# A change to a kernel

A Trainium2 kernel in raw Bass. Each change is traced through the code before it is run; then its result is given, and at the end why.

## The inputs

From the reference program:

~~~python
D_MODEL = 1024
BATCH = 1
SEQ = 512
DEPTH = 2
N_MEM = 256
D_MIX = D_MODEL
D_DIFF = D_MIX // 2
N_DIFF_HEADS = 4
DIFF_V_DIM = D_DIFF // N_DIFF_HEADS
DIFF_QK_DIM = DIFF_V_DIM // 2
ROPE_DIM = DIFF_QK_DIM // 4
ROPE_THETA = 500000.0
D_GMLP = D_MIX - D_DIFF
N_GMLP_GROUPS = 4
GMLP_GROUP_DIM = D_GMLP // N_GMLP_GROUPS
CHUNK = 128
Q_BLOCK = 128
N_CROSS_HEADS = 4
CROSS_HEAD_DIM = D_MODEL // N_CROSS_HEADS
D_FF = ((8 * D_MODEL // 3 + 255) // 256) * 256
D_IN = 3 * D_DIFF + 2 * D_GMLP
NORM_EPS = 1e-6
NEG_INF = -1e30
kernel_name = 'hybrid_diffattn_gmlp_macaron'
_drawn_inputs = setup_inputs
def setup_inputs(seed: int = 0) -> dict:
    key = jax.random.key(seed)
    ks = jax.random.split(key, 32)
    f32 = jnp.float32
    def nrm(k, shape, fan_in):
        return jax.random.normal(k, shape, f32) * (fan_in ** -0.5)
    def gain(k, shape):
        return 1.0 + 0.02 * jax.random.normal(k, shape, f32)
    L = DEPTH
    return {
        'x': jax.random.normal(ks[0], (BATCH, SEQ, D_MODEL), f32),
        'mem': jax.random.normal(ks[1], (BATCH, N_MEM, D_MODEL), f32),
        'positions': jnp.broadcast_to(jnp.arange(SEQ, dtype=jnp.int32)[None, :], (BATCH, SEQ)),
        'ffn1_norm': gain(ks[2], (L, D_MODEL)),
        'ffn1_wgu': nrm(ks[3], (L, D_MODEL, 2 * D_FF), D_MODEL),
        'ffn1_wd': nrm(ks[4], (L, D_FF, D_MODEL), D_FF),
        'mix_norm': gain(ks[5], (L, D_MODEL)),
        'w_in': nrm(ks[6], (L, D_MODEL, D_IN), D_MODEL),
        'lam_q1': 0.1 * jax.random.normal(ks[7], (L, DIFF_QK_DIM), f32),
        'lam_k1': 0.1 * jax.random.normal(ks[8], (L, DIFF_QK_DIM), f32),
        'lam_q2': 0.1 * jax.random.normal(ks[9], (L, DIFF_QK_DIM), f32),
        'lam_k2': 0.1 * jax.random.normal(ks[10], (L, DIFF_QK_DIM), f32),
        'subln': gain(ks[11], (L, DIFF_V_DIM)),
        'gmlp_ln_g': gain(ks[12], (L, N_GMLP_GROUPS, GMLP_GROUP_DIM)),
        'gmlp_ln_b': 0.02 * jax.random.normal(ks[13], (L, N_GMLP_GROUPS, GMLP_GROUP_DIM), f32),
        'gmlp_ws': nrm(ks[14], (L, N_GMLP_GROUPS, CHUNK, CHUNK), CHUNK),
        'gmlp_bs': gain(ks[15], (L, N_GMLP_GROUPS, CHUNK)),
        'w_out': nrm(ks[16], (L, D_MIX, D_MODEL), D_MIX),
        'cross_norm': gain(ks[17], (L, D_MODEL)),
        'mem_norm': gain(ks[18], (L, D_MODEL)),
        'cross_wq': nrm(ks[19], (L, D_MODEL, D_MODEL), D_MODEL),
        'cross_wkv': nrm(ks[20], (L, D_MODEL, 2 * D_MODEL), D_MODEL),
        'cross_wo': nrm(ks[21], (L, D_MODEL, D_MODEL), D_MODEL),
        'ffn2_norm': gain(ks[22], (L, D_MODEL)),
        'ffn2_wgu': nrm(ks[23], (L, D_MODEL, 2 * D_FF), D_MODEL),
        'ffn2_wd': nrm(ks[24], (L, D_FF, D_MODEL), D_FF),
        'final_norm': gain(ks[25], (D_MODEL,)),
    }
def setup_inputs(seed=0):
    import zlib
    import numpy as np
    out = dict(_drawn_inputs(seed))
    spreads = {}
    factors = {'ffn1_norm': 4.313,
     'lam_q2': 5.189,
     'subln': 4.606,
     'gmlp_ln_g': 8.0,
     'gmlp_ln_b': 8.0,
     'gmlp_bs': 5.954,
     'cross_norm': 8.0,
     'mem_norm': 8.0,
     'ffn2_norm': 6.488,
     'final_norm': 2.816}
    for name, (base, spread) in spreads.items():
        noise = np.random.default_rng([zlib.crc32(name.encode()), seed]).standard_normal(out[name].shape)
        drawn = base * np.exp(spread * noise) if base else spread * noise
        out[name] = __import__('jax').numpy.asarray(drawn.astype(out[name].dtype))
    for name, factor in factors.items():
        out[name] = (out[name] * factor).astype(out[name].dtype)
    return out
~~~

## The kernel

This version passes the check below. Parts that the changes do not touch are left out, as marked.

~~~python
import math
from contextlib import ExitStack
import numpy as np
import concourse.bass as bass
from concourse import mybir
P = 128
D = 1024
S = 512
M = 256
LAYERS = 2
FF = 2816
KT = D // P
ST = S // P
# ... lines 14 to 18 left out
EPS = 1e-6
QK_SCALE = 64.0 ** -0.5
# ... lines 21 to 36 left out
STAGES = 4
BULK = 168 * 128
G_FFN1, G_FINAL, G_MIX, G_CROSS, G_FFN2, G_MEM, G_SUBLN = 0, 16, 24, 40, 56, 72, 88
HS = S // 2
FAST = 18
WHOLE = HT - FAST
CHUNKS = 8
# ... lines 44 to 46 left out
def chunk_tiles(c):
    return [2 * c, 2 * c + 1] if c < 2 else [3 * c - 2, 3 * c - 1, 3 * c]
# ... lines 49 to 60 left out
def hid_slot(t):
    return t % 5
# ... lines 63 to 74 left out
def macaron_kernel(nc, x, mem, positions, ffn1_norm, ffn1_wgu, ffn1_wd, mix_norm, w_in,
# ... lines 76 to 86 left out
    with ctx:
# ... lines 88 to 99 left out
        ones = sb("ones", [P, 8])
        gains = sb("gains", [P, 90])
        rope = sb("rope", [P, ST, 2, 2 * HALF])
        rtok = sb("rtok", [P, ST])
        msq = sb("msq", [P, ST])
        xsq = sb("xsq", [P, ST])
        m_half = sb("m_half", [P, 16])
# ... lines 107 to 144 left out
        sumsq = sb("sumsq", [P, S])
        tmp = sb("tmp", [P, 3, S])
# ... lines 147 to 151 left out
        sums = sb("sums", [P, 4, S], f32, sumsq_at)
# ... lines 153 to 158 left out
        wn_hi = sb("wn_hi", [P, 1536], f32r, sh + 52 * K1 + 64)
        wn_lo = sb("wn_lo", [P, 1536], f32r, sh + 58 * K1 + 192)
        hid_hi = sb("hid_hi", [P, 5, S], f32r, sh + 32 * K1)
        hid_lo = sb("hid_lo", [P, 5, S], f32r, sh + 42 * K1)
# ... lines 163 to 165 left out
        more_hi = sb("more_hi", [P, 2, 1536], f32r, sh + 64 * K1 + 192)
        more_lo = sb("more_lo", [P, 2, 1536], f32r, sh + 76 * K1 + 192)
# ... lines 168 to 205 left out
        scaled = sb("scaled", [P, KT, S], f32, hn_at)
        x_in = sb("x_in", [P, ST, D], f32, sh)
        rows = sb("rows", [90, P], f32, sh + 28 * K1)
        lam_in = sb("lam_in", [P, 4, LAYERS * 64], f32, sh + 29 * K1)
        lam_pr = sb("lam_pr", [P, 2, LAYERS, 64], f32, sh + 31 * K1)
# ... lines 211 to 218 stand in the diff
        gains_loaded = sem("gains_loaded")
        half_rounded = sem("half_rounded")
        pos_loaded = sem("pos_loaded")
        lam_loaded = sem("lam_loaded")
# ... lines 223 to 242 left out
        h_ready = sem("h_ready")
        hn_rounded = sem("hn_rounded")
        hn_ready = sem("hn_ready")
        sq_ready = sem("sq_ready")
        v_done = sem("v_done")
        sum_ready = sem("sum_ready")
        stat_done = sem("stat_done")
        ms_ready = sem("ms_ready")
        r_ready = sem("r_ready")
# ... lines 252 to 264 left out
        second_forms = sem("second_forms")
# ... lines 266 to 272 left out
        u0_read = sem("u0_read")
# ... lines 274 to 283 left out
        wn_ready = sem("wn_ready")
        d_done = sem("d_done")
        d_read = sem("d_read")
        hid_rounded = sem("hid_rounded")
        hid_ready = sem("hid_ready")
# ... lines 289 to 347 left out
        fin_turned = sem("fin_turned")
        fin_ready = sem("fin_ready")
        fin_ready_v = sem("fin_ready_v")
        out_stored = sem("out_stored")
        CHAIN = ST * 4 + 2 * ST + ST + 16 * 3 + HEADS * 2 + 1 + 2 * HEADS
        def unit_no(L, u, i=0, per=2):
            return L * UNITS + u + per * i
        def used(L, u, i=0, per=2):
            return unit_no(L, u, i, per) + 3
        def tile_no(L, stage, m):
            return KT + (L * STAGES + stage) * KT + m + 1
        def hn_no(L, stage, t):
            return (L * STAGES + stage) * KT + t + 1
        def sum_no(L, stage, m):
            return (L * STAGES + stage) * 9 + m + 2
        def hid_no(F, t):
            return F * HT + t + 1
        def whole_no(F, i):
            return F * WHOLE + i + 1
        def fast_no(F, q):
            return F * FAST + q + 1
        def step_no(F, q, n):
            return (F * FAST + q) * 3 + n
        def d_no(F, c, m):
            return (F * CHUNKS + c) * KT + m + 1
        def d_read_no(F, c, m):
            return (F * (CHUNKS - 1) + c) * KT + m + 1
        def wn_no(F, n):
            return F * 16 + n
        def wn_rounded_no(F, n):
            return F * 32 + n
        def down_bank(c, m):
# ... lines 380 to 385 stand in the diff
            return (0, 512, 1024, 0)[p] if tiles == 2 else (p % 2) * 768
        def piece(w, spare, c, p):
            tiles = len(chunk_tiles(c))
            if (c, p) == (0, 3):
                return spare[:, 4, :].rearrange("p (t c) -> p t c", c=256)
            a = quarter_at(p, tiles)
            return w[:, a:a + tiles * 256].rearrange("p (t c) -> p t c", c=256)
        def raw_quarter(u, p, tiles):
            b = (p % 2) * 256
            return raw[:, u % 2, 0:tiles * 512].rearrange("p (t c) -> p t c", c=512)[:, :, b:b + 256]
# ... lines 396 to 403 left out
        def _(sp):
            def load(L, u, i, per, parts):
                assert len(parts) == 2
                sp.wait_ge(w_split, unit_no(L, u, i, per) + 1)
                for (a, k, c, src) in parts:
                    dst = raw[:, u % 2, a:a + k * c].rearrange("p (k c) -> p k c", c=c)
                    sp.dma_start(dst, src.rearrange("o (k p) c -> (o p) k c", p=P))\
                      .then_inc(w_loaded[u % 2], 16)
            def first_load():
                for n in range(4):
                    for g in range(2):
                        c = g * 1024 + n * 256
                        dst = raw[:, 0, c:c + 256].rearrange("p (k c) -> p k c", c=P)
                        src = ffn1_wgu[0, n * 256:(n + 1) * 256, g * FF:g * FF + P]
                        sp.dma_start(dst, src.rearrange("(k p) c -> p k c", p=P)).then_inc(first_loaded[n], 16)
            def load_down(L, u, tiles, half, wd):
                sp.wait_ge(w_split, unit_no(L, u) + 1)
                n = len(tiles)
                dst = raw[:, u % 2, 0:n * 512].rearrange("p (t c) -> p t c", c=512)
                for a, b in ((0, n - 1), (n - 1, n)):
                    src = wd[L, (tiles[0] + a) * P:(tiles[0] + b) * P, half * 512:(half + 1) * 512]
                    sp.dma_start(dst[:, a:b, :], src.rearrange("(t p) c -> p t c", p=P)).then_inc(w_loaded[u % 2], 16)
            def ffn_loads(L, up, wgu, wd):
                F = 2 * L + (up == UP2)
                for kind, i in FFN_ORDER:
                    if kind == "S":
# ... lines 430 to 433 left out
                        col = fast_tile(i) * P
# ... lines 435 to 441 left out
                    elif kind == "N":
                        col = i * P
# ... lines 444 to 471 left out
            for n in range(2):
                for c in range(2):
                    for t in (2 * n, 2 * n + 1):
                        sp.wait_ge(fin_ready if t % 2 == 0 else fin_ready_v, 2 * n + c + 1)
# ... lines 476 to 479 left out
        def _(pool):
            pool.memset(ident[:, :], 0.0).then_inc(setup_pool, 1)
            pool.memset(ones[:, :], 1.0).then_inc(setup_pool, 1)
            pool.memset(mask[:, :], 0.0).then_inc(setup_pool, 1)
            pool.memset(m_half[:, :], -0.5).then_inc(setup_pool, 1)
# ... lines 485 to 489 left out
            def clear_sum(first_sum):
                pool.memset(sumsq[:, :], 0.0).then_inc(sum_ready, 1)
            def add_square(sq_no, before, m2):
                pool.wait_ge(sq_ready, sq_no)
                pool.wait_ge(sum_ready, before)
                pool.tensor_tensor(out=sumsq[:, :], in0=sumsq[:, :], in1=tmp[:, m2, :], op=ALU.add)\
                    .then_inc(sum_ready, 1)
            def inverse_rms(n):
                pool.wait_ge(ms_ready, n)
                pool.tensor_tensor(out=rtok[:, :], in0=msq[:, :], in1=m_half[:, 0:ST], op=ALU.pow)\
                    .then_inc(r_ready, 1)
            def stage_sums(L, stage, stats_before):
                if L * 4 + stats_before > 1:
                    pool.wait_ge(stat_done, L * 4 + stats_before - 1)
                if stage in (0, 3):
# ... lines 505 to 512 stand in the diff
                inverse_rms(L * 4 + 2)
                pool.wait_ge(small_loaded, L * 64 + 64)
                pool.affine_select(out=wsr[:, :, :], in_=wsr[:, :, :], compare_op=ALU.is_ge, fill=0.0,
                                   base=0, pattern=[[0, HEADS], [-1, P]], channel_multiplier=1)\
                    .then_inc(ws_masked, 1)
                pool.wait_ge(var_ready, L + 1)
                pool.tensor_tensor(out=rstd[:, :, :], in0=vareps[:, :, :],
                                   in1=m_half[:, :].rearrange("p (a b) -> p a b", b=HEADS), op=ALU.pow)\
                    .then_inc(rstd_ready, 1)
                pool.wait_ge(mem_ms_ready, L + 1)
                pool.tensor_tensor(out=mss[:, 2, :], in0=mss[:, 1, :], in1=m_half[:, 0:MT], op=ALU.pow)\
                    .then_inc(mem_r_ready, 1)
                for hd in range(HEADS):
                    pool.wait_ge(oms_ready, L * 4 + hd + 1)
                    pool.tensor_tensor(out=rh[:, :], in0=msh[:, :], in1=m_half[:, 0:ST], op=ALU.pow)\
                        .then_inc(rh_powered, 1)
                    pool.wait_ge(rh_powered, L * 4 + hd + 1)
                    pool.tensor_tensor(out=rh[:, :], in0=rh[:, :], in1=rs[:, hd, 0, :], op=ALU.mult)\
                        .then_inc(rh_ready, 1)
                stage_sums(L, 1, 2)
# ... lines 533 to 540 stand in the diff
                act.dma_start(dst, src).then_inc(gains_loaded, 16)
            act.dma_start(rows[G_FFN1:G_FFN1 + LAYERS * KT, :], ffn1_norm.rearrange("l (t p) -> (l t) p", p=P))\
               .then_inc(ffn1_gain_loaded, 16)
            for col, g in ((G_MIX, mix_norm), (G_CROSS, cross_norm), (G_FFN2, ffn2_norm),
                           (G_MEM, mem_norm)):
                load_gains(rows[col:col + LAYERS * KT, :], g.rearrange("l (t p) -> (l t) p", p=P))
            load_gains(rows[G_FINAL:G_FINAL + KT, :], final_norm.rearrange("(t p) -> t p", p=P))
            load_gains(rows[G_SUBLN:G_SUBLN + LAYERS, :], subln)
            act.dma_start(pos_i[:, :], positions[0].rearrange("(t p) -> t p", p=P)).then_inc(pos_loaded, 16)
            for n, v in enumerate([lam_q1, lam_k1, lam_q2, lam_k2]):
                act.dma_start(lam_in[:, n, :], v.rearrange("l d -> (l d)").unsqueeze(0).to_broadcast([P, LAYERS * 64]))\
                   .then_inc(lam_loaded, 16)
            def round_unit(L, u, i=0, per=2):
# ... lines 554 to 557 left out
                act.activation(w_hi[:, s, :], raw[:, s, :], ACT.Copy).then_inc(w_rounded, 1)
            def round_tile(no, m, gcol):
                act.wait_ge(h_ready, no)
                act.activation(hn_hi[:, slice(m, m + 1), :], h[:, slice(m, m + 1), :], ACT.Copy,
                               scale=gains[:, slice(gcol, gcol + 1)]).then_inc(hn_rounded, 1)
            def square_tile(m, b, sum_before):
                if sum_before > 0:
                    act.wait_ge(sum_ready, sum_before)
                act.activation(tmp[:, b:b + 1, :], h[:, slice(m, m + 1), :], ACT.Square).then_inc(sq_ready, 1)
            def copy_rb(n, bank):
                act.wait_ge(rb_done, n)
                act.activation(rb[:, :], ps[:, bank, :], ACT.Copy).then_inc(rb_ready, 1)
# ... lines 570 to 612 left out
            def ffn(L, f, up, stage, rb_no, gain, next_gain, next_unit):
# ... lines 614 to 620 left out
                def pair_scaled(k):
                    if k >= 2:
                        act.wait_ge(t_made, F * 12 + 3 * (k - 1))
                    for b in range(2):
                        last = act.activation(tb[:, k % 2, b, :], h[:, k + 4 * b, :], ACT.Copy,
                                              scale=gains[:, gain + k + 4 * b:gain + k + 4 * b + 1])
# ... lines 627 to 777 left out
                final = (L, f) == (LAYERS - 1, 1)
                fast_hid(FAST - 2)
                copy_c(FAST - 1)
                down_round(CHUNKS - 1, 0)
                u = wait_raw("DB", CHUNKS - 1)
                act.wait_ge(second_product, step_no(F, FAST - 2, 3))
                act.activation(more_hi[:, 0, :], raw[:, u % 2, 0:1536], ACT.Copy).then_inc(w_rounded, FFN_UNITS - 3)
# ... lines 785 to 790 stand in the diff
                    if n:
                        act.wait_ge(s_split, fast_no(F, FAST - 1))
                    else:
# ... lines 794 to 811 stand in the diff
                act.wait_ge(hn_ready, hn_no(L, 1, KT - 1))
                for t in range(MT):
                    act.dma_start(mem_in[:, t, :], mem[0, t * P:(t + 1) * P, :]).then_inc(mem_loaded, 16)
                act.dma_start(wsr[:, :, :], gmlp_ws[slice(L, L + 1)].rearrange("o g t s -> (o t) g s")).then_inc(small_loaded, 16)
                def load_vector(dst, src):
                    act.dma_start(dst[:, :], src[slice(L, L + 1)].rearrange("o g c -> o (g c)").to_broadcast([P, HEADS * P]))\
# ... lines 818 to 821 left out
                act.wait_ge(stat_done, L * 4 + 1)
# ... lines 823 to 825 left out
                act.wait_ge(r_ready, L * 4 + 2)
# ... lines 827 to 864 left out
                def round_turned(n, dst):
                    act.wait_ge(qk_turned, L * 8 + n + 1)
                    t = n % ST
                    act.activation(dst[:, :, t * P:(t + 1) * P],
                                   ps[:, t, :].rearrange("p (g c) -> p g c", c=P), ACT.Copy,
                                   scale=QK_SCALE if n < ST else 1.0).then_inc(qkT_rounded, 1)
# ... lines 871 to 883 left out
                def round_mg(half):
                    act.wait_ge(mem_turned, L * 2 + half + 1)
                    for n in range(4):
                        m = 4 * half + n
                        act.activation(mg_hi[:, m, :], ps[:, 4 + n // 2, (n % 2) * M:(n % 2 + 1) * M], ACT.Copy,
                                       scale=gains[:, slice(L * KT + G_MEM + m, L * KT + G_MEM + m + 1)]).then_inc(mg_rounded, 1)
# ... lines 890 to 968 left out
                def round_qc(hd):
                    b = hd % 2
                    act.wait_ge(w_used, used(L, WQ + hd))
                    act.activation(qc_hi[:, b, :, :], ps[:, 4 + 2 * b:6 + 2 * b, :], ACT.Copy).then_inc(qc_rounded, 1)
# ... lines 973 to 988 left out
                for hd in range(HEADS):
# ... lines 990 to 992 left out
                    act.activation(wc_hi[:, :, :], ps[:, 2:4, :], ACT.Copy).then_inc(wc_rounded, 1)
# ... lines 994 to 998 left out
                        round_unit(L, CO)
                    act.wait_ge(cpv_done, L * 4 + hd + 1)
                    act.activation(o_hi[:, 2 * hd:2 * hd + 2, :], ps[:, 2:4, :], ACT.Copy).then_inc(o_rounded, 1)
                    if hd == 0:
# ... lines 1003 to 1014 stand in the diff
                s = u % 2
                dve.wait_ge(w_rounded, unit_no(L, u, i, per) + 1)
                z = 2048
                dve.tensor_tensor(out=w_lo[:, s, 0:z], in0=raw[:, s, 0:z], in1=w_hi[:, s, 0:z].bitcast(f32),
                                  op=ALU.subtract).then_inc(w_split, 1)
            def split_half(L, u, half):
                s = u % 2
                if half == 0:
# ... lines 1023 to 1029 left out
            def add_tile(products, m, bank, factor):
                dve.wait_ge(w_used, products)
                dve.scalar_tensor_tensor(out=h[:, slice(m, m + 1), :], in0=ps[:, bank:bank + 1, :], scalar=factor,
                                         in1=h[:, slice(m, m + 1), :], op0=ALU.mult, op1=ALU.add).then_inc(h_ready, 1)
            def low_tile(no, m, gcol):
                dve.wait_ge(hn_rounded, no)
                dve.scalar_tensor_tensor(out=hn_lo[:, slice(m, m + 1), :], in0=h[:, slice(m, m + 1), :],
                                         scalar=gains[:, slice(gcol, gcol + 1)],
                                         in1=hn_hi[:, slice(m, m + 1), :].bitcast(f32),
                                         op0=ALU.mult, op1=ALU.subtract).then_inc(hn_ready, 1)
            def mean_square(n, bank, col=0):
                dve.wait_ge(stat_done, n - 1)
                dve.tensor_scalar(msq[:, :], ps[:, bank, col:col + ST], 1.0 / D, EPS, ALU.mult, ALU.add)\
                   .then_inc(ms_ready, 1)
# ... lines 1044 to 1120 left out
            def ffn(L, f, up, stage, stat_no, next_gain, next_unit):
                F = 2 * L + f
                base = unit_no(L, up)
                final = (L, f) == (LAYERS - 1, 1)
                def pair_made(k):
                    dve.wait_ge(t_scaled, F * 4 + k + 1)
                    no = F * 12 + 3 * k
# ... lines 1128 to 1201 left out
                def form_sums(q):
# ... lines 1203 to 1205 left out
                    no = 3 * (fast_no(F, q) - 1)
# ... lines 1207 to 1252 left out
                def add_last(m):
                    dve.wait_ge(d_done, d_no(F, CHUNKS - 1, m))
                    dve.wait_ge(d_read, d_read_no(F, CHUNKS - 2, m))
                    dve.scalar_tensor_tensor(out=h[:, m, :], in0=ps[:, down_bank(CHUNKS - 1, m), :], scalar=0.5,
                                             in1=h[:, m, :], op0=ALU.mult, op1=ALU.add).then_inc(h_ready, 1)
# ... lines 1258 to 1420 left out
                down_split(CHUNKS - 1, 0)
                dve.wait_ge(w_rounded, base + FFN_UNITS)
                u = up + FFN_UNITS - 1
                dve.tensor_tensor(out=more_lo[:, 0, :], in0=raw[:, u % 2, 0:1536], in1=more_hi[:, 0, :].bitcast(f32),
                                  op=ALU.subtract)
                gate1(FAST - 1)
                up0(FAST - 1)
                fast_scale(FAST - 1)
                fast_product_(FAST - 1)
                add_gap(FAST, 2)
# ... lines 1431 to 1449 stand in the diff
                after_add(0)
                after_add(1)
                add_last(4)
                split_unit(L, next_unit)
                for m in range(5, KT):
                    add_last(m)
                    after_add(m - 3)
# ... lines 1457 to 1462 left out
            for L in range(0, LAYERS):
# ... lines 1464 to 1483 left out
                dve.tensor_scalar(vareps[:, :, :], mv[:, :, :, 1], EPS, None, ALU.add).then_inc(var_ready, 1)
                dve.wait_ge(mem_sq_ready, L * 2 + 2)
                dve.tensor_scalar(mss[:, 1, :], mss[:, 0, :], 1.0 / D, EPS, ALU.mult, ALU.add).then_inc(mem_ms_ready, 1)
# ... lines 1487 to 1726 left out
                                      in1=o_hi[:, 2 * hd:2 * hd + 2, :].bitcast(f32), op=ALU.subtract)\
                       .then_inc(o_ready, 1)
                    if hd == 0:
                        low_qc(3)
# ... lines 1731 to 1743 stand in the diff
                pe.matmul(dst, a_hi, b_hi, start=start, stop=False)
                pe.matmul(dst, a_hi, b_lo, start=False, stop=False)
                return pe.matmul(dst, a_lo, b_hi, start=False, stop=stop)
            def wait_unit(L, u, i=0, per=2):
# ... lines 1748 to 1750 left out
            def token_sums(sum_no_, bank):
                pe.wait_ge(sum_ready, sum_no_)
# ... lines 1753 to 1755 left out
                last.then_inc(stat_done, 1)
            def broadcast(values, bank, done_sem):
# ... lines 1758 to 1766 left out
            for n in range(2 * ST):
# ... lines 1768 to 1770 left out
                if n == 6:
                    pe.wait_ge(h_ready, 2)
# ... lines 1773 to 1784 left out
            def fin_turn(t, m):
                return pe.transpose(ps[:, FIN_BANK[t] + m // 4, (m % 4) * P:(m % 4 + 1) * P],
                                    scaled[:, m, t * P:(t + 1) * P], ident[:, :])
            def ffn(L, f, up, stage):
# ... lines 1789 to 1791 left out
                final = (L, f) == (LAYERS - 1, 1)
                def wait_split(kind, i):
                    pe.wait_ge(w_split, base + FFN_AT[kind, i] + 3)
# ... lines 1795 to 1845 left out
                def down_halves(bank, t, weights, first, stop):
                    b = hid_slot(t)
                    w_h, w_l = weights
                    for n, (w, src) in enumerate(((w_h, hid_hi), (w_h, hid_lo), (w_l, hid_hi))):
                        for half in range(2):
                            c = slice(half * HS, (half + 1) * HS)
                            opens = first and n == 0 and half == 0
                            last = pe.matmul(ps[:, bank, c], w, src[:, b, c], start=opens, stop=stop and n == 2,
                                             skip_group_check=half == 1)
# ... lines 1855 to 1872 left out
                def gap(n, g):
                    c, gaps = gap_products(n)
                    tiles = chunk_tiles(c)
                    for m, t in gaps[g]:
                        p = m // 2
                        if t == 0:
# ... lines 1879 to 1884 left out
                            else:
                                pe.wait_ge(d_read, d_read_no(F, c - 1, m + 6))
                            if m % 2 == 0:
                                if p % 2 == 0:
                                    pe.wait_ge(wn_ready, wn_no(F, 2 + 2 * c + p // 2))
                                else:
                                    wait_split("DA" if p == 1 else "DB", c)
                        if m == 0:
                            pe.wait_ge(hid_ready, hid_no(F, tiles[t]))
# ... lines 1894 to 1896 left out
                        if t == len(tiles) - 1:
                            last.then_inc(d_done, 1)
                def last_chunk():
                    c = CHUNKS - 1
                    tiles = chunk_tiles(c)
                    def one(m, n):
                        if m < 4:
                            a = (m // 2) * 768 + n * 256 + (m % 2) * P
                            weights = wn_hi[:, a:a + P], wn_lo[:, a:a + P]
                        else:
                            a = n * 512 + (m % 4) * P
                            weights = more_hi[:, 0, a:a + P], more_lo[:, 0, a:a + P]
                        return down_tile(down_bank(c, m), tiles[n], weights, n == 0, n == 2)
                    pe.wait_ge(wn_ready, wn_no(F, 2 + 2 * c))
                    pe.wait_ge(u0_read, fast_no(F, FAST - 3))
                    for n in range(2):
                        pe.wait_ge(hid_ready, hid_no(F, tiles[n]))
                        for m in range(2):
                            one(m, n)
                    wait_split("DA", c)
                    for m in (2, 3):
                        pe.wait_ge(d_read, d_read_no(F, c - 1, m + 4))
                        for n in range(2):
                            one(m, n)
                    pe.wait_ge(hid_ready, hid_no(F, tiles[2]))
                    for m in range(4):
                        one(m, 2).then_inc(d_done, 1)
                    for m in range(4, KT):
# ... lines 1925 to 1945 stand in the diff
                        b_hi, b_lo = src(k)
                        pe.matmul(dst, a_hi, b_hi, start=start and k == 0, stop=False, skip_group_check=not start)
                        pe.matmul(dst, a_hi, b_lo, start=False, stop=False, skip_group_check=not start)
                        last = pe.matmul(dst, a_lo, b_hi, start=False, stop=k == 3, skip_group_check=not start)
                    return last
                def fast_step(q, *parts):
                    b = q % 2
                    X, W, Y = ps[:, pair(q), 0:HS], ps[:, pair(q) + 1, 0:HS], ps[:, pair(q) + 1, HS:S]
                    form, more = (form_hi, form_lo), (more_hi[:, b, :], more_lo[:, b, :])
# ... lines 1955 to 1958 left out
                    if 1 in parts:
                        pe.wait_ge(first_forms, 2 * fast_no(F, q) - 1)
                        if q >= 3:
                            pe.wait_ge(x_read, fast_no(F, q - 3))
                            pe.wait_ge(u0_read, fast_no(F, q - 3))
                        elif q == 0:
                            pe.wait_ge(n_read, whole_no(F, 2))
                        else:
                            pe.wait_ge(d_read, d_read_no(F, 0, 5) if q == 1 else d_read_no(F, 1, 1))
                        fast_part(X, 0, form, block(0, 0), True)
                        fast_part(Y, 512, form, block(1, 0), True).then_inc(first_product, 1)
                    if 2 in parts:
                        pe.wait_ge(first_forms, 2 * fast_no(F, q))
                        pe.wait_ge(g0_read, fast_no(F, q))
# ... lines 1973 to 1977 left out
                    if 4 in parts:
                        pe.wait_ge(second_forms, fast_no(F, q))
                        pe.wait_ge(b_copied, fast_no(F, q))
                        fast_part(X, 512, more, mixed(0), False).then_inc(second_product, 1)
                    if 5 in parts:
                        pe.wait_ge(c_copied, fast_no(F, q))
                        fast_part(X, 0, more, block(1, 1), False).then_inc(second_product, 1)
                    if 6 in parts:
                        pe.wait_ge(s_split, fast_no(F, q))
                        pe.wait_ge(u1_read, fast_no(F, q))
# ... lines 1988 to 1999 left out
                for n in range(FAST + 1):
# ... lines 2001 to 2004 left out
                    gap(n, 0)
                    if n < FAST:
                        fast_step(n, 2, 3)
                    gap(n, 1)
# ... lines 2009 to 2015 stand in the diff
                    for t in range(ST):
                        last = pe.matmul(ps[:, 3, t:t + 1], tmp[:, 0, t * P:(t + 1) * P], ones[:, 0:1],
                                         start=True, stop=True)
                    last.then_inc(ostat_done, 1)
# ... lines 2020 to 2022 left out
            def token_unit(L, u, s, bank, n_tok, src_hi, src_lo, stage=None, wait=None, tile_done=None):
                wait_unit(L, u)
                for k4 in range(4):
                    k = 4 * s + k4
                    if stage is not None:
                        pe.wait_ge(hn_ready, hn_no(L, stage, k))
# ... lines 2029 to 2047 left out
            for L in range(0, LAYERS):
# ... lines 2049 to 2052 left out
                def after_ms(t):
                    if t == 3:
                        pe.wait_ge(ms_ready, L * 4 + 2)
# ... lines 2056 to 2124 left out
                def attn_out(t, ks):
                    last = feature_unit(L, WO + t, 4 + 2 * t, ks, cat_tile, first=ks[0] == 4, last_part=ks[-1] == 3,
                                        before=lambda k: pe.wait_ge(attn_ready, L * 4 + k + 1) if k < 4 else None)
# ... lines 2128 to 2152 left out
                def cross_kv(s):
# ... lines 2154 to 2160 left out
                    for k in range(KT):
                        dst = ps[:, kv_bank(n), c * M:(c + 1) * M]
# ... lines 2163 to 2219 left out
                def queries(hd, ks=range(KT)):
# ... lines 2221 to 2224 left out
                    last = feature_unit(L, WQ + hd, 4 + 2 * (hd % 2), ks, hn_tile,
                                        first=ks[0] == 0, last_part=ks[-1] == KT - 1,
                                        before=(lambda k: pe.wait_ge(hn_ready, hn_no(L, 2, k))) if hd == 0 else None)
# ... lines 2228 to 2259 left out
                def cross_out(t, ks):
# ... lines 2261 to 2263 left out
                    last = feature_unit(L, CO + t, 4 + 2 * t, ks, lambda k: (o_hi[:, k, :], o_lo[:, k, :]),
                                        first=ks[0] == 0, last_part=ks[-1] == 7,
                                        before=lambda k: pe.wait_ge(o_ready, L * 4 + k // 2 + 1))
# ... lines 2267 to 2293 left out
                cross_out(1, [4, 5, 6, 7])
                for t in range(2, 4):
                    wait_unit(L, CO + t)
                    pe.wait_ge(h_ready, tile_no(L, 2, 2 * t - 3))
# ... lines 2298 to 2328 stand in the diff
def kernel(**inputs):
    import numpy as _np
    import concourse.bacc as _bacc
    from concourse import mybir as _mybir
# ... lines 2333 to 2343 left out
~~~

## The check

Each version is built for the chip and then run in the instruction-level simulator with its race detector on. The run must end, and the outputs must be finite and agree with the reference within bounds. A version can fail by a data race, a semaphore race, a deadlock, NaN or inf, wrong values, a read of memory that it has not written, or a refusal by the build. The simulator fills memory that was never written with NaN and refuses most reads of bytes that still belong to an earlier tile.

## Change 1, to the kernel above

~~~diff
--- before.py
+++ after.py
@@ -211,8 +211,9 @@
         pos_i = sb("pos_i", [ST, P], i32, sh + 33 * K1)
         pos_f = sb("pos_f", [ST, P], f32, sh + 34 * K1)
         o_sb = sb("o_sb", [P, ST, D], f32, sh + 16 * K1)
-        FIN_BANK = (0, 2, 4, 6)
-        STAT_BANK, STAT_COL = FIN_BANK[2] + 1, 3 * P
+        FIN_BANK = (0, 2, 0, 2)
+        STAT_BANK, STAT_COL = FIN_BANK[0] + 1, 3 * P
+        token_half = [slice(half * HS, (half + 1) * HS) for half in range(2)]
         ps = ctx.enter_context(nc.psum_tensor("ps", [P, 8, 512], f32))
         x_loaded = [sem(f"x_loaded{t}") for t in range(ST)]
         ffn1_gain_loaded = sem("ffn1_gain_loaded")
@@ -380,6 +381,10 @@
             if c in (0, CHUNKS - 1):
                 return 4 * (c > 0) + m % 4
             return 2 + m if c == 1 and m < 2 else 6 + m % 2
+        def final_place(m, half):
+            if half == 0 and m >= 4:
+                return m - 4, 0
+            return 4 + m % 4, half * HS if m < 4 else 0
         def pair(q):
             return 2 * ((q + 2) % 3)
         def quarter_at(p, tiles):
@@ -505,8 +510,26 @@
                     pool.wait_ge(second_forms, fast_no(2 * L + stage // 3, FAST - 1))
                 clear_sum(0)
                 for m in range(KT):
-                    if (L, stage, m) != (LAYERS - 1, 3, KT - 1):
-                        add_square(tile_no(L, stage, m) - KT, sum_no(L, stage, m) - 1, m % 2)
+                    add_square(tile_no(L, stage, m) - KT, sum_no(L, stage, m) - 1, m % 2)
+            def final_sums(L):
+                before = sum_no(L, 3, -1)
+                def invert(half):
+                    c = slice(2 * half, 2 * half + 2)
+                    pool.wait_ge(ms_ready, LAYERS * 4 + 1 + half)
+                    pool.tensor_tensor(out=rtok[:, c], in0=msq[:, c], in1=m_half[:, 0:2], op=ALU.pow).then_inc(r_ready, 1)
+                pool.wait_ge(stat_done, L * 4 + 3)
+                pool.wait_ge(second_forms, fast_no(2 * L + 1, FAST - 1))
+                clear_sum(0)
+                for half in range(2):
+                    c = token_half[half]
+                    for m in range(KT - 1):
+                        pool.wait_ge(sq_ready, tile_no(L, 3, m) - KT + half * KT)
+                        pool.wait_ge(sum_ready, before + half * (KT - 1) + m)
+                        pool.tensor_tensor(out=sumsq[:, c], in0=sumsq[:, c], in1=tmp[:, m % 2, c], op=ALU.add)\
+                            .then_inc(sum_ready, 1)
+                        if half and m == 0:
+                            invert(0)
+                invert(1)
             for L in range(0, LAYERS):
                 inverse_rms(L * 4 + 1)
                 stage_sums(L, 0, 1)
@@ -533,8 +556,10 @@
                 inverse_rms(L * 4 + 3)
                 stage_sums(L, 2, 3)
                 inverse_rms(L * 4 + 4)
-                stage_sums(L, 3, 4)
-            inverse_rms(LAYERS * 4 + 1)
+                if L < LAYERS - 1:
+                    stage_sums(L, 3, 4)
+                else:
+                    final_sums(L)
         @block.scalar
         def _(act):
             def load_gains(dst, src):
@@ -785,6 +810,13 @@
                 fast_silu_(FAST - 1)
                 down_round(CHUNKS - 1, 1)
                 fast_hid(FAST - 1)
+                def out_copy(half):
+                    t = 2 * half
+                    act.wait_ge(r_ready, LAYERS * 4 + 1 + half)
+                    act.wait_ge(fin_turned, half + 1)
+                    for c in range(2):
+                        act.activation(o_sb[:, t, c * 512:(c + 1) * 512], ps[:, FIN_BANK[t] + c, :],
+                                       ACT.Copy, scale=rtok[:, t:t + 1]).then_inc(fin_ready, 1)
                 def round_next(n):
                     u = next_unit + n
                     act.wait_ge(w_loaded[n], 32 * (L * (UNITS // 2) + u // 2 + 1))
@@ -794,18 +826,26 @@
                         act.wait_ge(first_product, step_no(F, FAST - 1, 3))
                     act.activation(w_hi[:, n, :], raw[:, n, :], ACT.Copy).then_inc(w_rounded, 1)
                 act.wait_ge(second_forms, fast_no(F, FAST - 1))
+                if final:
+                    for half in range(2):
+                        c = token_half[half]
+                        for m in range(KT):
+                            act.wait_ge(h_ready, tile_no(L, stage, m) + half * KT)
+                            if m >= 2 or not half:
+                                act.wait_ge(sum_ready, sum_no(L, stage, m) - 2 + half * (KT - 1))
+                            act.activation(tmp[:, m % 2, c], h[:, m, c], ACT.Square).then_inc(sq_ready, 1)
+                            if half and m == 4:
+                                out_copy(0)
+                    out_copy(1)
+                    return
                 for m in range(KT):
-                    if m == 2 and not final:
+                    if m == 2:
                         round_next(0)
-                    if m == 4 and not final and f == 0:
+                    if m == 4 and f == 0:
                         round_next(1)
-                    no = tile_no(L, stage, m)
-                    if final:
-                        act.wait_ge(h_ready, no)
-                    else:
-                        round_tile(no, m, L * KT + next_gain + m)
+                    round_tile(tile_no(L, stage, m), m, L * KT + next_gain + m)
                     square_tile(m, m % 2, sum_no(L, stage, m) - 2)
-                if not final and f == 1:
+                if f == 1:
                     round_next(1)
             for L in range(0, LAYERS):
                 ffn(L, 0, UP1, 0, L * 3 + 1, L * KT + G_FFN1, G_MIX, GV)
@@ -1003,12 +1043,6 @@
                         round_qc(3)
                 projected(2, CO, G_FFN2)
                 ffn(L, 1, UP2, 3, L * 3 + 3, L * KT + G_FFN2, G_FFN1 + KT, UNITS)
-            act.wait_ge(r_ready, LAYERS * 4 + 1)
-            act.wait_ge(fin_turned, 1)
-            for t in (0, 2):
-                for c in range(2):
-                    act.activation(o_sb[:, t, c * 512:(c + 1) * 512], ps[:, FIN_BANK[t] + c, :],
-                                   ACT.Copy, scale=rtok[:, t:t + 1]).then_inc(fin_ready, 1)
         @block.vector
         def _(dve):
             def split_unit(L, u, i=0, per=2):
@@ -1431,19 +1465,44 @@
                 down_split(CHUNKS - 1, 1)
                 hid_low(fast_tile(FAST - 1), G[:, (FAST - 1) % 2, :])
                 def after_add(m):
-                    no = tile_no(L, stage, m)
-                    if final:
-                        dve.wait_ge(h_ready, no)
-                        dve.tensor_scalar(scaled[:, m, :], h[:, m, :], gains[:, G_FINAL + m:G_FINAL + m + 1], None, ALU.mult)\
-                           .then_inc(hn_ready, 1)
-                    else:
-                        low_tile(no, m, L * KT + next_gain + m)
+                    low_tile(tile_no(L, stage, m), m, L * KT + next_gain + m)
+                def final_add(m, half):
+                    c = token_half[half]
+                    bank, col = final_place(m, half)
+                    dve.wait_ge(d_done, d_no(F, CHUNKS - 1, m) + half * KT)
+                    dve.wait_ge(d_read, d_read_no(F, CHUNKS - 2, m))
+                    dve.scalar_tensor_tensor(out=h[:, m, c], in0=ps[:, bank, col:col + HS], scalar=0.5, in1=h[:, m, c],
+                                             op0=ALU.mult, op1=ALU.add).then_inc(h_ready, 1)
+                def final_gain(m, half):
+                    c = token_half[half]
+                    dve.wait_ge(h_ready, tile_no(L, stage, m) + half * KT)
+                    dve.tensor_scalar(scaled[:, m, c], h[:, m, c], gains[:, G_FINAL + m:G_FINAL + m + 1], None, ALU.mult)\
+                       .then_inc(hn_ready, 1)
+                def final_mean(half):
+                    c = slice(2 * half, 2 * half + 2)
+                    dve.wait_ge(stat_done, LAYERS * 4 + half)
+                    dve.tensor_scalar(msq[:, c], ps[:, STAT_BANK, STAT_COL + 2 * half:STAT_COL + 2 * half + 2],
+                                      1.0 / D, EPS, ALU.mult, ALU.add).then_inc(ms_ready, 1)
+                def out_copy(half):
+                    t = 2 * half + 1
+                    dve.wait_ge(r_ready, LAYERS * 4 + 1 + half)
+                    dve.wait_ge(fin_turned, half + 1)
+                    for c in range(2):
+                        dve.tensor_scalar(o_sb[:, t, c * 512:(c + 1) * 512], ps[:, FIN_BANK[t] + c, :], rtok[:, t:t + 1],
+                                          None, ALU.mult).then_inc(fin_ready_v, 1)
                 if final:
-                    for m in range(KT):
-                        add_last(m)
-                        if m:
-                            after_add(m - 1)
-                    after_add(KT - 1)
+                    for half in range(2):
+                        for m in range(KT):
+                            final_add(m, half)
+                            if m:
+                                final_gain(m - 1, half)
+                            if half and m == 1:
+                                final_mean(0)
+                            if half and m == 4:
+                                out_copy(0)
+                        final_gain(KT - 1, half)
+                    final_mean(1)
+                    out_copy(1)
                     return
                 for m in range(4):
                     add_last(m)
@@ -1731,13 +1790,6 @@
                 projected(2, CO, G_FFN2)
                 ffn(L, 1, UP2, 3, L * 4 + 4, G_FFN1 + KT, UNITS)
                 assert count[0] == CHAIN, count[0]
-            mean_square(LAYERS * 4 + 1, STAT_BANK, STAT_COL)
-            dve.wait_ge(r_ready, LAYERS * 4 + 1)
-            dve.wait_ge(fin_turned, 1)
-            for t in (1, 3):
-                for c in range(2):
-                    dve.tensor_scalar(o_sb[:, t, c * 512:(c + 1) * 512], ps[:, FIN_BANK[t] + c, :], rtok[:, t:t + 1],
-                                      None, ALU.mult).then_inc(fin_ready_v, 1)
         @block.tensor
         def _(pe):
             def product(dst, a_hi, a_lo, b_hi, b_lo, start, stop):
@@ -1925,21 +1977,97 @@
                         pe.wait_ge(h_ready, tile_no(L, stage, m - 4))
                         if m == 4:
                             wait_split("DB", CHUNKS - 1)
-                        if final and m == 6:
-                            pe.wait_ge(hn_ready, hn_no(LAYERS, 0, 3))
-                            for j in range(4):
-                                for t in range(3 if j < 3 else 2):
-                                    fin_turn(t, j)
-                        if final and m == 7:
-                            pe.wait_ge(hn_ready, hn_no(LAYERS, 0, 4))
-                            fin_turn(2, 3)
-                            for t in range(3):
-                                fin_turn(t, 4)
                         for n in range(3):
                             last = one(m, n)
                             if m == KT - 1 and n == 0:
                                 last.then_inc(w_used, FFN_UNITS - 3)
                         last.then_inc(d_done, 1)
+                def final_chunk():
+                    c = CHUNKS - 1
+                    tiles = chunk_tiles(c)
+                    turned = hn_no(LAYERS, 0, -1)
+                    def one(m, half, n):
+                        if m < 4:
+                            a = (m // 2) * 768 + n * 256 + (m % 2) * P
+                            w_h, w_l = wn_hi[:, a:a + P], wn_lo[:, a:a + P]
+                        else:
+                            a = n * 512 + (m % 4) * P
+                            w_h, w_l = more_hi[:, 0, a:a + P], more_lo[:, 0, a:a + P]
+                        bank, col = final_place(m, half)
+                        joins = half == 1 and m < 4
+                        b, cols = hid_slot(tiles[n]), token_half[half]
+                        for k, (w, src) in enumerate(((w_h, hid_hi), (w_h, hid_lo), (w_l, hid_hi))):
+                            last = pe.matmul(ps[:, bank, col:col + HS], w, src[:, b, cols],
+                                             start=n == 0 and k == 0 and not joins, stop=n == 2 and k == 2,
+                                             skip_group_check=joins)
+                        return last
+                    def whole(m, half):
+                        for n in range(3):
+                            last = one(m, half, n)
+                        last.then_inc(d_done, 1)
+                    def sums(half):
+                        pe.wait_ge(sum_ready, sum_no(L, 3, KT - 2) + half * (KT - 1))
+                        pe.wait_ge(sq_ready, tile_no(L, 3, KT - 1) - KT + half * KT)
+                        for t in range(2 * half, 2 * half + 2):
+                            c = slice(t * P, (t + 1) * P)
+                            dst = ps[:, STAT_BANK, STAT_COL + t:STAT_COL + t + 1]
+                            pe.matmul(dst, sumsq[:, c], ones[:, 0:1], start=True, stop=False)
+                            last = pe.matmul(dst, tmp[:, 1, c], ones[:, 0:1], start=False, stop=True)
+                        last.then_inc(stat_done, 1)
+                    pe.wait_ge(wn_ready, wn_no(F, 2 + 2 * c))
+                    pe.wait_ge(u0_read, fast_no(F, FAST - 3))
+                    for n in range(2):
+                        pe.wait_ge(hid_ready, hid_no(F, tiles[n]))
+                        for m in range(2):
+                            for half in range(2):
+                                one(m, half, n)
+                    wait_split("DA", c)
+                    for m in (2, 3):
+                        pe.wait_ge(d_read, d_read_no(F, c - 1, m + 4))
+                        for n in range(2):
+                            for half in range(2):
+                                one(m, half, n)
+                    pe.wait_ge(hid_ready, hid_no(F, tiles[2]))
+                    for m in range(4):
+                        one(m, 0, 2).then_inc(d_done, 1)
+                    wait_split("DB", CHUNKS - 1)
+                    pe.wait_ge(u0_read, fast_no(F, FAST - 1))
+                    for m in range(4, KT):
+                        whole(m, 0)
+                    for m in range(4):
+                        pe.wait_ge(h_ready, tile_no(L, stage, m))
+                        one(m, 1, 2).then_inc(d_done, 1)
+                    pe.wait_ge(hn_ready, turned + KT)
+                    for m in range(KT - 1):
+                        fin_turn(0, m)
+                    for m in range(4):
+                        fin_turn(1, m)
+                    sums(0)
+                    pe.wait_ge(h_ready, tile_no(L, stage, 0) + KT)
+                    whole(4, 1)
+                    for m in range(4, KT):
+                        fin_turn(1, m)
+                    pe.wait_ge(ms_ready, LAYERS * 4 + 1)
+                    fin_turn(0, KT - 1).then_inc(fin_turned, 1)
+                    for m in (5, 6, 7):
+                        pe.wait_ge(h_ready, tile_no(L, stage, m - 4) + KT)
+                        whole(m, 1)
+                    pe.wait_ge(hn_ready, turned + KT + 4)
+                    for t in (2, 3):
+                        pe.wait_ge(fin_ready if t == 2 else fin_ready_v, 1)
+                        for m in range(4):
+                            fin_turn(t, m)
+                    for t in (2, 3):
+                        pe.wait_ge(fin_ready if t == 2 else fin_ready_v, 2)
+                    pe.wait_ge(hn_ready, turned + KT + 7)
+                    for m in (4, 5, 6):
+                        for t in (2, 3):
+                            fin_turn(t, m)
+                    sums(1)
+                    pe.wait_ge(hn_ready, turned + 2 * KT)
+                    fin_turn(3, 7)
+                    pe.wait_ge(ms_ready, LAYERS * 4 + 2)
+                    fin_turn(2, 7).then_inc(fin_turned, 1)
                 def fast_part(dst, a, form, src, start):
                     for k in range(4):
                         a_hi, a_lo = (w[:, a + k * P:a + (k + 1) * P] for w in form)
@@ -2009,7 +2137,10 @@
                     if n:
                         fast_step(n - 1, 5, 6)
                     gap(n, 2)
-                last_chunk()
+                if final:
+                    final_chunk()
+                else:
+                    last_chunk()
             def head_norm(L, hd, part):
                 if part == 1:
                     pe.wait_ge(osq_ready, L * 4 + hd + 1)
@@ -2298,31 +2429,6 @@
                     feature_unit(L, CO + t, 4 + 2 * (t % 2), range(KT), lambda k: (o_hi[:, k, :], o_lo[:, k, :]))\
                         .then_inc(w_used, 1)
                 ffn(L, 1, UP2, 3)
-            last_tile = hn_no(LAYERS, 0, KT - 1)
-            pe.wait_ge(hn_ready, last_tile - 2)
-            for t in range(3):
-                fin_turn(t, KT - 3)
-            pe.wait_ge(hn_ready, last_tile - 1)
-            for t in range(3):
-                fin_turn(t, KT - 2)
-            for m in range(4):
-                fin_turn(3, m)
-            pe.wait_ge(sum_ready, (LAYERS * STAGES) * 9 - 1)
-            pe.wait_ge(sq_ready, LAYERS * STAGES * KT)
-            for t in range(ST):
-                c = slice(t * P, (t + 1) * P)
-                pe.matmul(ps[:, STAT_BANK, STAT_COL + t:STAT_COL + t + 1], sumsq[:, c], ones[:, 0:1], start=True, stop=False)
-                last = pe.matmul(ps[:, STAT_BANK, STAT_COL + t:STAT_COL + t + 1], tmp[:, 1, c], ones[:, 0:1],
-                                 start=False, stop=True)
-            last.then_inc(stat_done, 1)
-            pe.wait_ge(h_ready, tile_no(LAYERS - 1, 3, KT - 1))
-            for m in range(4, KT - 1):
-                fin_turn(3, m)
-            pe.wait_ge(hn_ready, last_tile)
-            for t in (0, 1, 3):
-                fin_turn(t, KT - 1)
-            pe.wait_ge(ms_ready, LAYERS * 4 + 1)
-            fin_turn(2, KT - 1).then_inc(fin_turned, 1)
 _INS = ['x', 'mem', 'positions', 'ffn1_norm', 'ffn1_wgu', 'ffn1_wd', 'mix_norm', 'w_in', 'lam_q1', 'lam_k1',
         'lam_q2', 'lam_k2', 'subln', 'gmlp_ln_g', 'gmlp_ln_b', 'gmlp_ws', 'gmlp_bs', 'w_out', 'cross_norm',
         'mem_norm', 'cross_wq', 'cross_wkv', 'cross_wo', 'ffn2_norm', 'ffn2_wgu', 'ffn2_wd', 'final_norm']
~~~

### Trace

1. Hunks in order.
   - Constants: `FIN_BANK` becomes (0, 2, 0, 2), `STAT_BANK` becomes 1 and `STAT_COL` stays 384. `token_half` is slices 0:256 and 256:512.
   - `final_place`: half 0 uses bank 4+m for m<4 and bank m-4 for m>=4, both at column 0. Half 1 uses bank 4+m%4, at column 256 for m<4 and column 0 for m>=4.
   - Pool: `final_sums` replaces the last `stage_sums` and the last `inverse_rms`.
   - ACT: squares per half, with `out_copy` for t = 0, 2.
   - DVE: `final_add`, `final_gain`, `final_mean`, and `out_copy` for t = 1, 3.
   - PE: `final_chunk` replaces `last_chunk` in the final FFN and the tail that followed it.

2. Semaphore bases, with L=1, stage=3, F=3.
   - `tile_no` gives 65+m, so `h_ready` stands at 64 before and runs 65..72, then 73..80.
   - `hn_no(LAYERS, 0, -1)` is 64, so `turned` is 64; gains make `hn_ready` 65..72, then 73..80.
   - `sq_ready` runs 57..64, then 65..72.
   - `before = sum_no(L, 3, -1)` is 64, the value after `clear_sum`. Adds run 65..71, then 72..78.
   - The removed `mean_square(LAYERS * 4 + 1, ...)` waited `stat_done` 8 and gave `ms_ready` 9. The new halves give `stat_done` 8, 9 and `ms_ready`, `r_ready` 9, 10.

   Each of these semaphores is raised here by one engine only.

3. Do the two halves sharing a bank spoil each other's sums? For m=0, `one(0, 0, 0)` has start true at k=0 in bank 4. The Trainium skill's PSUM page says the first flagged matmul clears the written bits of the whole bank. `one(0, 1, 0)` follows with `joins`, so start is false, and its first write at columns 256:512 overwrites. Later k and n accumulate. No other start hits bank 4 until `whole(4, 1)`, after `pe.wait_ge(h_ready, tile_no(L, stage, 0) + KT)` = 73, when `final_add(0, 1)` has read the columns. m=7 waits 76 for bank 7, the value that `final_add(3, 1)` gives. The sharing is sound.

4. Can PE write a bank while DVE reads it? `one(0, 0, 2)` ends half 0 of bank 4, and PE then goes on to bank 5. PE returns to bank 4 with `one(m, 1, 2)` only after `h_ready` 65, given by `final_add(0, 0)`. Half 0 of m=4..7 goes to banks 0..3, one bank each; transposes there start only after `hn_ready` 72, and `final_gain(7, 0)` follows all those adds in DVE order. Half 1 of m=4..7 uses banks 4..7, whose readers were just counted. No pair collides.

5. Were banks 0..3 free for `whole(4..7, 0)`? These hold the product pairs of q=16 (banks 0, 1) and q=17 (banks 2, 3). PE waits `hid_ready` for `tiles[2]` = 21, the last count for F=3, and `u0_read` of q=17. Printed DVE code ends that stretch with `hid_low(fast_tile(FAST - 1), ...)`, after gate, up and scale work; ACT has done `fast_silu_` and `fast_hid` by then. Some reader bodies are left out, but the hidden tile depends on their results. Banks 4, 5 keep the old wait on q=15, and 6, 7 keep `d_read_no(F, c - 1, m + 4)`.

6. Are the weights ready? m=2,3 follow `wait_split("DA", c)`, and m>=4 follow `wait_split("DB", CHUNKS - 1)`, before `whole(4, 0)`. The dropped `w_used` increment of FFN_UNITS-3 has no printed waiter in the final path.

7. Does `tmp` lose a square? Half 0, m=2: ACT waits `sum_ready` 65, the add of m=0. At m=7 it waits 70, the add of m=5, then fills slot 1. Half 1, m=0 and 1 have no sum wait, but write columns 256:512, not yet used in this stage, behind half 0's waits of 63 and 64. Half 1, m=2 waits 72, Pool's value after its add of m=0; m=7 waits 77. Pool omits m=7, and `sums` adds `tmp[:, 1, c]` through PE after `sq_ready` 64 or 72. Half 1 never touches columns 0:256, so `sums(0)` reads settled bytes. Both `sumsq` halves come from the full `clear_sum`, after `stat_done` 7 and `second_forms`.

8. Statistics in bank 1: `sums(0)` writes columns 384, 385, after `fin_turn(0, 0..6)` filled bank 0 and columns 0:384 of bank 1. Its start flags clear bits, not data, so the transposes stay. `final_mean(0)` reads bank 1 while PE works on bank 4 (`whole(4, 1)`) and bank 3 (`fin_turn(1, 4..7)`). `fin_turn(0, 7)`, which covers columns 384:512, waits `ms_ready` 9. For half 1, columns 386, 387 are written after `fin_ready` 2, and `fin_turn(2, 7)` waits `ms_ready` 10; between them PE writes only bank 3 with `fin_turn(3, 7)`.

9. Reuse of output banks: ACT copies t=0 from banks 0, 1 and DVE t=1 from banks 2, 3, both after `fin_turned` 1. PE writes t=2 in bank 0 after `fin_ready` 1 and in bank 1 after 2; t=3 does likewise with `fin_ready_v`. Source waits: `hn_ready` 76 covers half 1 m=0..3, 79 covers m=4..6, 80 covers m=7. `fin_turned` 2 is on the last transpose, and the Trainium skill's tensor engine page states that matmuls complete in program order.

10. Is there a wait cycle? DVE reaches `final_mean(0)` at half 1, m=1; `stat_done` 8 needs PE `sums(0)`, whose inputs are half 0 squares and adds, all earlier. Pool's `invert(0)` follows its half 1 m=0 add, needing `sq_ready` 65, which needs `h_ready` 73: available. ACT square m=3 waits for Pool's m=1 add, after `invert(0)`; nothing before `ms_ready` 9 needs that square. DVE and ACT block in `out_copy(0)` at m=4; PE reaches `fin_turned` 1 after `whole(4, 1)` and `ms_ready` 9. `whole(5..7, 1)` need `h_ready` 74..76, already given, and `hn_ready` 76 precedes DVE's copy. The second round ends with `stat_done` 9, `ms_ready` 10, `r_ready` 10, `fin_turned` 2. The chain is acyclic.

11. `o_sb` is now written while PE still runs half 1. It spans sh+16·K1 to sh+32·K1 for 16 KiB, if K1 is 1024; that line is left out. The remaining matmuls read `hid_hi` from 32·K1, `hid_lo` from 42·K1 and `more` from 64·K1. `fin_turned` 1 stands behind all fast steps and forms. No overlap appears.

12. Small shared tiles: `msq[:, c]` and `rtok[:, c]` are disjoint two-column slices per half, each read behind `ms_ready` or `r_ready`. `m_half[:, 0:2]` matches their shape. Pool touches only SBUF. DVE's additions take one PSUM input.

13. Stores wait for `2 * n + c + 1` on `fin_ready` for even t and `fin_ready_v` for odd t. The copies give 1, 2 for t=0, 1 and 3, 4 for t=2, 3, which agrees.

14. No fault was found. The riskiest access is the joined half-bank accumulation beside DVE's half 0 read, closed by `pe.wait_ge(h_ready, tile_no(L, stage, m))`; next is bank 0..3 reuse, closed by the `hid_ready` wait on `tiles[2]`. What remains open is left-out reader code. The forecast is a pass.

Verdict before the run: it passes the check (chance of passing: 88 in 100).

### Result

The version passed the check. It also gave the right result on a Trainium2 chip.

## Why change 1 passed

A near version failed with a data race:

~~~text
PsumBankConflict: PSUM bank conflict (core 0): DVE READ(ps) and the earlier PE WRITE(ps) both use PSUM bank 1, partitions 0-31, and nothing orders them: the earlier instruction is PE instruction #14648 and engine DVE is only synchronized with PE instructions through #14647.
Prior Instruction I-26096 :  PE Matmult wait:S[hn_ready]>=80 out=[dt.float32@ps_set+768:[[4096, 128], [1, 128]]] in=[dt.float32@ident_49_set:[[128, 128], [1, 128]], dt.float32@scaled_148_set+3328:[[4096, 128], [1, 128]]] start_tensor_calc=True stop_tensor_calc=True is_transpose=True tile_size=(128, 128) tile_position=(0, 0) 
[cut]
~~~

From that version to this one:

~~~diff
--- before.py
+++ after.py
@@ -2060,12 +2060,11 @@
                     for t in (2, 3):
                         pe.wait_ge(fin_ready if t == 2 else fin_ready_v, 2)
-                    pe.wait_ge(hn_ready, turned + KT + 6)
-                    for m in (4, 5):
+                    pe.wait_ge(hn_ready, turned + KT + 7)
+                    for m in (4, 5, 6):
                         for t in (2, 3):
                             fin_turn(t, m)
                     sums(1)
                     pe.wait_ge(hn_ready, turned + 2 * KT)
-                    for t, m in ((2, 6), (3, 6), (3, 7)):
-                        fin_turn(t, m)
+                    fin_turn(3, 7)
                     pe.wait_ge(ms_ready, LAYERS * 4 + 2)
                     fin_turn(2, 7).then_inc(fin_turned, 1)
~~~

The easiest place to break is bank 1. `STAT_BANK` is `FIN_BANK[0] + 1` = 1, and with `FIN_BANK = (0, 2, 0, 2)` the upper half of t=2's output lies there too. After `sums(1)` raises `stat_done`, `final_mean(1)` reads columns 386 and 387, and until `ms_ready` 10 PE must leave the bank alone. Here only `fin_turn(3, 7)` lies between, and it writes bank 3; `pe.wait_ge(ms_ready, LAYERS * 4 + 2)` holds back `fin_turn(2, 7)`.

The near version put `fin_turn(2, 6)` in that gap. The message fits: `ps_set+768` is bank 1, column 256, and `scaled_148_set+3328` is 6·512 + 2·128, with `S[hn_ready]>=80`. DVE is synchronized only through #14647, likely the last matmul of `sums(1)`; #14648 is the transpose behind it. The part of the message shown does not print the DVE instruction; likely it is `final_mean(1)`.

The columns are disjoint, but the deciding rule, from the PSUM skill page and matched by the message, is that two engines may not use one bank and quadrant unordered. This version writes m=6 before `sums(1)`, so the `stat_done` wait covers it. The half 0 round has the same shape: after `sums(0)` PE writes banks 4 and 3 until `ms_ready` 9.

The trace in hindsight. The forecast was right. Step 8 decided it: it found that between `sums(1)` and `ms_ready` 10 "PE writes only bank 3", which is exactly what the near version lacked. Step 14 ranked the joined half banks as riskiest instead, though steps 3 and 4 closed those soundly. Step 5 rests partly on left-out readers of banks 0 to 3, and step 11 on an unprinted `K1`; the pass shows no conflict there in the simulator, and the chip run gave the right result.

To carry over. When a statistic shares a PSUM bank with other output, list every PE write between the matmul that signals the reader and the wait for that reader's answer, and compare banks, since disjoint columns do not help.
